# A change to a kernel

A Trainium2 kernel in raw Bass. Each change is traced through the code before it is run; then its result is given, and at the end why.

## The inputs

From the reference program:

~~~python
D_MODEL = 2048
BATCH = 1
SEQ = 512
DEPTH = 2
CHUNK = 64
EPS = 1e-6
NUM_BUCKETS = 32
MAX_DISTANCE = 1024
N_ATTN_HEADS = 16
A_HEADS = N_ATTN_HEADS
A_KV_HEADS = 4
A_HEAD_DIM = D_MODEL // 32
A_WIDTH = A_HEADS * A_HEAD_DIM
A_KV_WIDTH = A_KV_HEADS * A_HEAD_DIM
A_WINDOW = 128
B_HEADS = 4
B_QK_DIM = D_MODEL // 16
B_V_DIM = D_MODEL // 8
B_QK_WIDTH = B_HEADS * B_QK_DIM
B_V_WIDTH = B_HEADS * B_V_DIM
B_CONV = 4
C_HEADS = N_ATTN_HEADS
C_HEAD_DIM = D_MODEL // 16
C_WIDTH = C_HEADS * C_HEAD_DIM
C_LATENT = D_MODEL // 4
C_IDX_HEADS = 8
C_IDX_DIM = D_MODEL // 32
C_TOPK_MAX = 256
C_QUERY_BLOCK = 128
EVEN_WIDTHS = (A_WIDTH, A_KV_WIDTH, A_KV_WIDTH, A_WIDTH,
               B_QK_WIDTH, B_QK_WIDTH, B_V_WIDTH, B_HEADS, B_HEADS, B_V_WIDTH, B_V_WIDTH)
EVEN_IN = sum(EVEN_WIDTHS)
EVEN_OUT = A_WIDTH + B_V_WIDTH
ODD_WIDTHS = (C_WIDTH, C_LATENT, C_IDX_HEADS * C_IDX_DIM, C_IDX_DIM, C_IDX_HEADS, C_WIDTH)
ODD_IN = sum(ODD_WIDTHS)
def setup_inputs(seed: int = 0) -> dict:
    key = jax.random.key(seed)
    ks = jax.random.split(key, 24)
    ne = (DEPTH + 1) // 2
    no = DEPTH // 2
    f32 = jnp.float32
    def nrm(k, shape, scale):
        return jax.random.normal(k, shape, f32) * scale
    def gain(k, shape):
        return 1.0 + 0.02 * jax.random.normal(k, shape, f32)
    return {
        'x': nrm(ks[0], (BATCH, SEQ, D_MODEL), 1.0),
        'rel_bias': nrm(ks[1], (NUM_BUCKETS, N_ATTN_HEADS), 0.3),
        'norm_even': gain(ks[2], (ne, D_MODEL)),
        'w_in_even': nrm(ks[3], (ne, D_MODEL, EVEN_IN), D_MODEL ** -0.5),
        'a_q_norm': gain(ks[4], (ne, A_HEAD_DIM)),
        'a_k_norm': gain(ks[5], (ne, A_HEAD_DIM)),
        'a_sinks': nrm(ks[6], (ne, A_HEADS), 0.5),
        'b_conv_w': nrm(ks[7], (ne, B_CONV, 2 * B_QK_WIDTH), B_CONV ** -0.5),
        'b_conv_b': nrm(ks[8], (ne, 2 * B_QK_WIDTH), 0.02),
        'b_i_bias': nrm(ks[9], (ne, B_HEADS), 0.1),
        'b_f_bias': jnp.linspace(3.0, 6.0, B_HEADS, dtype=f32)[None, :] + nrm(ks[10], (ne, B_HEADS), 0.1),
        'b_out_norm': gain(ks[11], (ne, B_V_WIDTH)),
        'w_out_even': nrm(ks[12], (ne, EVEN_OUT, D_MODEL), EVEN_OUT ** -0.5),
        'norm_odd': gain(ks[13], (no, D_MODEL)),
        'w_in_odd': nrm(ks[14], (no, D_MODEL, ODD_IN), D_MODEL ** -0.5),
        'c_kv_norm': gain(ks[15], (no, C_LATENT)),
        'c_w_uk': nrm(ks[16], (no, C_LATENT, C_HEAD_DIM), C_LATENT ** -0.5),
        'c_w_uv': nrm(ks[17], (no, C_HEADS, C_LATENT, C_HEAD_DIM), C_LATENT ** -0.5),
        'c_q_norm': gain(ks[18], (no, C_HEAD_DIM)),
        'c_k_norm': gain(ks[19], (no, C_HEAD_DIM)),
        'w_out_odd': nrm(ks[20], (no, C_WIDTH, D_MODEL), C_WIDTH ** -0.5),
    }
def setup_inputs(seed=0):
    import zlib
    import numpy as np
    out = dict(_drawn_inputs(seed))
    spreads = {}
    factors = {'norm_even': 4.534,
     'a_q_norm': 8.0,
     'a_k_norm': 8.0,
     'a_sinks': 8.0,
     'b_conv_b': 8.0,
     'b_i_bias': 200.0,
     'b_out_norm': 7.924,
     'norm_odd': 4.739,
     'c_kv_norm': 8.0,
     'c_q_norm': 8.0,
     'c_k_norm': 8.0}
    for name, (base, spread) in spreads.items():
        noise = np.random.default_rng([zlib.crc32(name.encode()), seed]).standard_normal(out[name].shape)
        drawn = base * np.exp(spread * noise) if base else spread * noise
        out[name] = __import__('jax').numpy.asarray(drawn.astype(out[name].dtype))
    for name, factor in factors.items():
        out[name] = (out[name] * factor).astype(out[name].dtype)
    return out
~~~

## The kernel

This version passes the check below. Parts that the changes do not touch are left out, as marked.

~~~python
from contextlib import ExitStack
import numpy as np
import concourse.bass as bass
from concourse import mybir
F32 = mybir.dt.float32
F32R = mybir.dt.float32r
BF16 = mybir.dt.bfloat16
BYTES = {F32: 4, F32R: 4, BF16: 2}
ALU = mybir.AluOpType
ACT = mybir.ActivationFunctionType
AX = mybir.AxisListType.X
P = 128
D = 2048
T = 512
KT = D // P
# ... lines 16 to 21 stand in the diff
M_HEADS, M_QK, M_V = 4, 128, 256
C_HEADS, C_DIM, C_LAT, C_IH, C_ID, TOPK = 16, 128, 512, 8, 64, 128
LT = C_LAT // P
K0 = 0
GATES = 4
A0 = 5
M0 = A0 + 2 * A_PAIRS
E0 = M0 + 8 * M_HEADS
# ... lines 30 to 37 stand in the diff
def _cols(n):
    global NCOL
    NCOL += n
    return NCOL - n
G_EVEN = _cols(KT)
G_ODD = _cols(KT)
G_AQ = _cols(1)
G_AK = _cols(1)
G_LAT = _cols(LT)
G_CQ = _cols(1)
G_CK = _cols(1)
SINKS = _cols(8 * A_PAIRS)
# ... lines 50 to 54 left out
NBUCKET = 32
class Panel:
    def __init__(self, base, j=0, per=0):
        self.n = base + per * j
        self.slot = base % 2
        self.fills = base // 2 + (per // 2) * j + 1
        self.primed = not isinstance(self.n, int) or self.n >= 2
class OwnSteps:
    def __init__(self, eng, sem):
        self.eng, self.sem, self.base, self.k = eng, sem, 0, 0
    def mark(self, ins):
        ins.then_inc(self.sem, 1)
        self.k += 1
    def settle(self):
        self.eng.wait_ge(self.sem, self.base + self.k)
    def link(self, ins):
        self.mark(ins)
        self.settle()
    def enter(self, i, first, per):
        self.start = self.base + self.k
        self.base, self.k, self.per = self.start + (i - first) * per, 0, per
    def leave(self, count):
        assert self.k == self.per, (self.k, self.per)
        self.base, self.k = self.start + count * self.per, 0
# ... lines 79 to 96 left out
EVEN, ODD = Unit(True), Unit(False)
def trunk_program(nc, panels, xT, cols_in, const_src, onehot_in, rel_in, wuk_src, outT):
# ... lines 99 to 107 left out
    def zone(start):
        at = [start]
# ... lines 110 to 115 left out
        place.at = at
# ... lines 117 to 121 left out
    raw = [fixed(f"raw{i}", [P, KT, P]) for i in range(2)]
    wh = [fixed(f"wh{i}", [P, KT, P], F32R) for i in range(2)]
    wl = [fixed(f"wl{i}", [P, KT, P], F32R) for i in range(2)]
# ... lines 125 to 138 left out
    iwt = fixed("iwt", [P, TT, C_IH])
    v8 = fixed("v8", [P, 8])
    region = top[0]
# ... lines 142 to 184 left out
    zm.at[0] = early_end
# ... lines 186 to 196 left out
    zo = zone(region)
    V = zo("V", [P, TT, C_HEADS * C_DIM])
    kk = zo("kk", [P, T])
    q_c = zo("q_c", [P, T])
    zf_c = zo("zf_c", [P, T])
    s_o = zo.at[0]
    S_c = zo("S_c", [P, 1280])
    pt_o = zo.at[0]
# ... lines 205 to 207 left out
    sq_c = zo("sq_c", [P, T])
    mask_c = zo("mask_c", [P, 1280], BF16)
    th_c = os_c
    zq = zone(s_o)
    kfc = zq("kfc", [P, T])
    zq = zone(pt_o)
    ksqc = zq("ksqc", [P, T])
    krc = zq("krc", [P, T])
    zq = zone(region)
# ... lines 217 to 225 stand in the diff
    latf = zx("latf", [P, LT, T])
    sc = zx("sc", [P, 1152])
    wuk = zx("wuk", [P, LT, C_DIM])
    assert zx.at[0] <= xs_at + 4 * KT * T
    zt = zone(region)
# ... lines 231 to 235 left out
    SC_AT = {1: 0, 2: 256, 3: 640}
# ... lines 237 to 239 left out
    ones = const[:, ONES:ONES + P]
# ... lines 241 to 243 left out
    with ExitStack() as ctx:
        B = [ctx.enter_context(nc.psum_tensor(f"B{i}", [P, T], F32)) for i in range(8)]
        def sem(name):
            return ctx.enter_context(nc.semaphore(name))
        raw_in = [sem("raw_in0"), sem("raw_in1")]
        (hi_done, lo_done, mm_done, evac_done, h_hi, h_lo, const_in, tab_in, tab_mm, tab_sb, tab_out, toep_out,
         x_sq, x_ss, ss_mm, ss_rt, setup, identb_ok, rstd_ok) = map(sem, (
             "hi_done lo_done mm_done evac_done h_hi h_lo const_in tab_in tab_mm tab_sb tab_out toep_out "
             "x_sq x_ss ss_mm ss_rt setup identb_ok rstd_ok").split())
        x_in = [sem(f"x_in{i}") for i in range(4)]
        (ksq_ok, kss_mm, krt_ok, kd_ok, vT_mm, vA_ok, gate_f, gate_u, gate_a, acol_mm, acol_ok) = map(sem, (
            "ksq_ok kss_mm krt_ok kd_ok vT_mm vA_ok gate_f gate_u gate_a acol_mm acol_ok").split())
        (sq_ok, qss_mm, rtq_ok, lg_mm, bias_in, negm_ok, sk_ok, p_ok, pt_mm, pt_ok, pv_mm, os_ok, oT_mm, cat_ok,
         th_ok) = map(sem, ("sq_ok qss_mm rtq_ok lg_mm bias_in negm_ok sk_ok p_ok pt_mm pt_ok pv_mm os_ok oT_mm "
                            "cat_ok th_ok").split())
        (m_par, m_conv, m_cth, m_qk, m_bc, m_st, m_T, m_E, m_sel, m_P, m_vT, m_vA, m_gth, m_num, m_h, m_hsq, m_ss,
         m_rtk, m_cat, m_em) = map(sem, ("m_par m_conv m_cth m_qk m_bc m_st m_T m_E m_sel m_P m_vT m_vA m_gth m_num m_h "
                                   "m_hsq m_ss m_rtk m_cat m_em").split())
# ... lines 262 to 271 stand in the diff
        def pt_of(u, j):
            return 4 * j if u.even else 4 * A_PAIRS + ODD.banks * j
        block = ctx.enter_context(nc.Block())
        @block.sync
        def _(sp):
            def load(pn):
                if pn.primed:
                    sp.wait_ge(lo_done, pn.n - 1)
                sp.dma_start(raw[pn.slot][:, :, :].rearrange("p k c -> p (k c)"),
# ... lines 281 to 289 left out
            with sp.Fori(1, NPANEL // 2) as i:
# ... lines 291 to 293 left out
        def _(pool):
# ... lines 295 to 306 left out
            for c in range(1, 4):
                pool.wait_ge(x_sq, c + 1)
                pool.tensor_tensor(ss4[:, :, :], ss4[:, :, :], sq4[:, :, :], ALU.add).then_inc(x_ss, 1)
# ... lines 310 to 322 left out
            with pool.Fori(1, M_HEADS + 1) as made:
                pool.wait_ge(cat_ok, A_PAIRS)
                pool.wait_ge(m_E, made)
                for s in range(TT):
                    blk = E[:, EOFF[s]:EOFF[s] + P]
                    last = pool.affine_select(out=blk, in_=blk, pattern=[[1, P]], compare_op=ALU.is_ge, fill=0.0,
                                              base=0, channel_multiplier=-1)
# ... lines 330 to 337 left out
            def even_out(i, last=False):
                for s in range(2):
                    m = 2 * i + s
                    pool.wait_ge(evac_done, E0 + m + 1)
                    pool.dma_start(x1T[bass.ds(m, 1), :, :].rearrange("a p n -> p (a n)"),
                                   xs[:, bass.ds(m, 1), :].rearrange("p a n -> p (a n)")).then_inc(x1_out, 16)
# ... lines 344 to 346 left out
                    own.link(pool.tensor_tensor(ptmp[:, :], tile, tile, ALU.mult))
                    add = pool.tensor_tensor(ssum[:, :], ssum[:, :], ptmp[:, :], ALU.add)
                    add.then_inc(x1_ss, 1) if last and s else own.link(add)
            with pool.Fori(0, KT // 2 - 1) as i:
# ... lines 351 to 353 left out
            even_out(KT // 2 - 1, last=True)
            pool.wait_ge(x1_out, 16 * KT)
            pool.wait_ge(h_lo, 3 * KT)
            pool.dma_start(wuk[:, :, :], wuk_src).then_inc(wuk_in, 16)
            def load_bias_c(h):
# ... lines 359 to 364 stand in the diff
            pool.wait_ge(pv_mm, A_PAIRS + C_HEADS)
            load_res(x1T, 0, 0)
            load_res(x1T, 1, 1)
            def odd_out(i, last=False):
                for s in range(2):
# ... lines 370 to 375 left out
            with pool.Fori(0, KT // 2 - 1) as i:
# ... lines 377 to 381 left out
        def _(pe):
            def mm(out, lhsT, rhs, start=True, stop=True):
                return nc.tensor.matmul(out, lhsT, rhs, start=start, stop=stop)
            def main_panel(pn, conv=None, between=None):
                pe.wait_ge(lo_done, pn.n + 1)
                if pn.primed:
                    pe.wait_ge(evac_done, pn.n - 1)
                acc, w1, w2 = B[pn.slot], wh[pn.slot], wl[pn.slot]
                for k in range(KT):
                    if between and k in between:
                        between[k]()
                    if conv is not None:
                        pe.wait_ge(h_lo, KT * conv + k + 1)
                    mm(acc[:, :], w1[:, k, :], hh[:, k, :], k == 0, False)
                    mm(acc[:, :], w1[:, k, :], hl[:, k, :], False, False)
                    last = mm(acc[:, :], w2[:, k, :], hh[:, k, :], False, k == KT - 1)
                last.then_inc(mm_done, 1)
# ... lines 399 to 403 left out
            def logits(u, j):
                q, sq, k = (None, sq_a, kd) if u.even else (q_c, sq_c, kk)
                pe.wait_ge(sq_ok, u_of(u, j) + 1)
# ... lines 407 to 411 left out
                for b, t, h, w, bank, c, _ in u.blocks:
                    dst = B[bank][:, c:c + w]
# ... lines 414 to 418 left out
                    else:
                        mm(dst, q_c[:, t * P:(t + 1) * P], kk[:, 0:w], True, False)
                        mask = mask_c[:, ODD.blocks[t][6]:ODD.blocks[t][6] + w]
                    last = mm(dst, identb[:, :], mask, False, True)
                last.then_inc(lg_mm, 1)
            def transpose_weights(u, j):
                S = S_a if u.even else S_c
                pe.wait_ge(p_ok, u_of(u, j) + 1)
                n = len(u.pv)
                for i, (b, s, _) in enumerate(u.pv):
                    last = nc.tensor.transpose(B[2 + i // 4][:, (i % 4) * P:(i % 4 + 1) * P], S[:, s:s + P], ident)
                    if i % 4 == 3 or i == n - 1:
                        last.then_inc(pt_mm, 1)
            def weighted_values(u, j):
                PT, n = PT_a if u.even else PT_c, len(u.pv)
                for i, (b, _, vt) in enumerate(u.pv):
                    if i % 4 == 0:
                        pe.wait_ge(pt_ok, pt_of(u, j) + i // 4 + 1)
                    if u.even:
                        rhs = vA[:, vt, bass.ds((j // 2) * A_DIM, A_DIM)]
                    else:
                        rhs = V[:, vt, bass.ds(j * C_DIM, C_DIM)]
# ... lines 441 to 446 stand in the diff
            pe.wait_ge(const_in, 32)
            pe.wait_ge(tab_in, 32)
            mm(B[2][0:16, 0:512], rel_sb[:, :], once[:, 0:512])
            mm(B[3][0:16, 0:NREL - 512], rel_sb[:, :], once[:, 512:NREL]).then_inc(tab_mm, 1)
            def sum_squares():
                pe.wait_ge(x_ss, 3)
                for k in range(4):
                    last = mm(B[7][:, :], ones, ss4[:, k, :], k == 0, k == 3)
                last.then_inc(ss_mm, 1)
            main_panel(Panel(0), conv=0)
            main_panel(Panel(1), between={8: sum_squares})
            main_panel(Panel(2))
            for p in range(2):
                if p:
                    main_panel(Panel(3))
                pe.wait_ge(ksq_ok, p + 1)
                mm(B[2 + p][:, :], block1, ksq[p][:, :]).then_inc(kss_mm, 1)
            pe.wait_ge(evac_done, 3)
            transpose4(B[4], vf[0]).then_inc(vT_mm, 1)
            main_panel(Panel(4))
            pe.wait_ge(evac_done, 4)
            transpose4(B[5], vf[1]).then_inc(vT_mm, 1)
            def gate_columns():
                pe.wait_ge(gate_a, 1)
                for t in range(TT):
                    last = nc.tensor.transpose(B[7][:, 4 * t:4 * t + 4], ga[:, t * P:(t + 1) * P], ident[0:4, 0:4])
                last.then_inc(acol_mm, 1)
            main_panel(Panel(5))
            main_panel(Panel(6), between={8: gate_columns})
            pe.wait_ge(kd_ok, 2)
            pe.wait_ge(setup, 1)
            pe.wait_ge(identb_ok, 1)
# ... lines 479 to 500 stand in the diff
                    pe.wait_ge(gate_a, 2)
                mm(B[5][:, :], selcur[:, :], rows[:, 0, :])
                mm(B[6][:, :], selcur[:, :], rows[:, 1, :]).then_inc(m_bc, 1)
                pe.wait_ge(m_qk, 2 * h + 2)
                for s, (bank, c) in enumerate([(2, 0), (3, 0), (4, 0), (3, 384)]):
                    last = mm(B[bank][:, c:c + T - s * P], ks[:, s * P:(s + 1) * P], qs[:, s * P:T])
                last.then_inc(m_st, 1)
                main_panel(pn[3])
                if first:
                    pe.wait_ge(cat_ok, A_PAIRS)
                pe.wait_ge(evac_done, pn[2].n + 1)
                transpose4(B[7], mvf[0]).then_inc(m_vT, 1)
                main_panel(pn[4])
# ... lines 514 to 516 left out
                main_panel(pn[5])
# ... lines 518 to 532 left out
                main_panel(pn[7], between={2: head_squares})
            head(0, first=True)
            with pe.Fori(1, M_HEADS) as h:
                head(h)
            main_panel(Panel(E0), conv=1)
            main_panel(Panel(E0 + 1))
            with pe.Fori(1, KT // 2) as i:
                main_panel(Panel(E0, i, 2))
                main_panel(Panel(E0 + 1, i, 2))
            main_panel(Panel(IKW), conv=2)
            pe.wait_ge(x1_ss, 1)
            mm(B[7][:, :], ones, ssum[:, :]).then_inc(ss_mm, 1)
            main_panel(Panel(IKW + 1))
            main_panel(Panel(IKW + 2))
            pe.wait_ge(evac_done, IKW + 1)
            pe.wait_ge(ss_rt, 2)
            for t in range(TT):
                last = nc.tensor.transpose(B[7][:, C_IH * t:C_IH * (t + 1)], iwf[:, t * P:(t + 1) * P],
                                           ident[0:C_IH, 0:C_IH])
            last.then_inc(iw_mm, 1)
# ... lines 553 to 579 stand in the diff
                if g == 0:
                    pe.wait_ge(latl_ok, LT)
                    pe.wait_ge(evac_done, U0)
                    pe.wait_ge(rl_ok, 3 * C_IH)
                if g >= 2:
                    pe.wait_ge(evac_done, pn.n - 1)
                w1 = wh[pn.slot][:, :, :].rearrange("p (c a) n -> p c (a n)", c=LT)
                w2 = wl[pn.slot][:, :, :].rearrange("p (c a) n -> p c (a n)", c=LT)
                for t in range(TT):
                    dst = B[4 * (g % 2) + t][:, :]
                    tok = slice(t * P, (t + 1) * P)
                    for c in range(LT):
                        mm(dst, lath[:, c, tok], w1[:, c, :], c == 0, False)
                        mm(dst, lath[:, c, tok], w2[:, c, :], False, False)
                        last = mm(dst, latl[:, c, tok], w1[:, c, :], False, c == LT - 1)
                last.then_inc(mm_done, 1)
            pe.wait_ge(wuk_in, 16)
            pe.wait_ge(evac_done, U0 + 3)
# ... lines 598 to 608 stand in the diff
            with pe.Fori(1, C_HEADS) as j:
                unit(ODD, O0, j)
            main_panel(Panel(F0), conv=3, between={
                13: lambda: transpose_weights(ODD, C_HEADS - 1),
                14: lambda: weighted_values(ODD, C_HEADS - 1),
                15: lambda: outputs(ODD, C_HEADS - 1)})
            main_panel(Panel(F0 + 1))
            with pe.Fori(1, KT // 2) as i:
                main_panel(Panel(F0, i, 2))
                main_panel(Panel(F0 + 1, i, 2))
        @block.scalar
        def _(act):
            own = OwnSteps(act, act_own)
            A = nc.scalar.activation
            def split_hi(pn):
                act.wait_ge(raw_in[pn.slot], 16 * pn.fills)
                if pn.primed:
                    act.wait_ge(mm_done, pn.n - 1)
                A(wh[pn.slot][:, :, :], raw[pn.slot][:, :, :], ACT.Copy).then_inc(hi_done, 1)
            def act_hi(k, gain=None):
                A(hh[:, k, :], xs[:, k, :], ACT.Copy, scale=col(gain + k) if gain is not None else 1.0)\
                    .then_inc(h_hi, 1)
# ... lines 631 to 636 stand in the diff
                    A(sq_a[0:64, :], qm[0:64, 0, :], ACT.Square)
# ... lines 638 to 645 stand in the diff
                    act.wait_ge(pt_mm, pt_of(u, j) + i + 1)
                    w = min(T, P * len(u.pv) - i * T)
                    A(PT[:, i * T:i * T + w], B[2 + i][:, 0:w], ACT.Copy).then_inc(pt_ok, 1)
            def after_z(u, j, last=False):
                base = (A0 if u.even else O0) + 1
# ... lines 651 to 654 left out
                if not last:
                    split_hi(Panel(base + 2, j, 2))
                else:
                    for k in range(KT - 1):
                        act.wait_ge(cat_ok, A_PAIRS + k + 1)
                        act_hi(k)
                act.wait_ge(evac_done, Panel(base, j, 2).n + 1)
# ... lines 662 to 672 left out
            for c in range(4):
# ... lines 674 to 678 left out
                A((sq4 if c else ss4)[:, :, :], xs[:, 4 * c:4 * c + 4, :], ACT.Square).then_inc(x_sq, 1)
# ... lines 680 to 688 left out
            for p in range(2):
                split_hi(Panel(2 + p))
                act.wait_ge(evac_done, p + 1)
                A(ksq[p][:, :], kf[p][:, :], ACT.Square).then_inc(ksq_ok, 1)
# ... lines 693 to 705 left out
            A(gu[:, :], gu[:, :], ACT.Ln, bias=ones[0:4, 0:1]).then_inc(gate_u, 1)
# ... lines 707 to 714 left out
            def head(h, first=False, last=False):
                pn = [Panel(M0 + u, h, 8) for u in range(10)]
                def ahead(u):
                    act.wait_ge(mm_done, pn[u].n + 1)
                    split_hi(pn[u + 2])
# ... lines 720 to 785 left out
            def ahead(n):
                act.wait_ge(mm_done, n + 1)
                split_hi(Panel(n + 2))
            act.wait_ge(ss_mm, 2)
            A(rt_tmp[:, :], B[7][:, :], ACT.Sqrt, bias=epsc[:, :], scale=1.0 / D).then_inc(ss_rt, 1)
            for n in range(IKW, IKW + 3):
                ahead(n)
            act.wait_ge(iw_mm, 1)
            A(iwt[:, :, :].rearrange("p t h -> p (t h)"), B[7][:, 0:TT * C_IH], ACT.Copy,
              scale=float(C_IH) ** -0.5).then_inc(iw_ok, 1)
            for n in range(IKW + 3, CKV):
                ahead(n)
            done = 0
            def relu_scores(t):
# ... lines 800 to 829 stand in the diff
            with act.Fori(1, C_HEADS - 1) as j:
                after_q(ODD, j)
                after_z(ODD, j)
            after_q(ODD, C_HEADS - 1)
            after_z(ODD, C_HEADS - 1, last=True)
            move_blocks(ODD, C_HEADS - 1)
            act.wait_ge(cat_ok, A_PAIRS + KT)
            act_hi(KT - 1)
            split_hi(Panel(F0 + 1))
            with act.Fori(0, KT // 2 - 1) as i:
# ... lines 840 to 843 left out
        def _(dve):
            own = OwnSteps(dve, dve_own)
            V_ = nc.vector
            def split_lo(pn):
                dve.wait_ge(hi_done, pn.n + 1)
                V_.tensor_tensor(wl[pn.slot][:, :, :], raw[pn.slot][:, :, :], wh[pn.slot][:, :, :].bitcast(F32),
                                 ALU.subtract).then_inc(lo_done, 1)
            def evac(pn, out, rows_=slice(0, P), out_rows=None):
                dve.wait_ge(mm_done, pn.n + 1)
                return V_.tensor_tensor(out, B[pn.slot][rows_, :], rstd[rows_, :], ALU.mult)
            def act_lo(k, phase, gain=None):
                dve.wait_ge(h_hi, KT * phase + k + 1)
                hi = hh[:, k, :].bitcast(F32)
                if gain is None:
                    ins = V_.tensor_tensor(hl[:, k, :], xs[:, k, :], hi, ALU.subtract)
                else:
                    ins = V_.scalar_tensor_tensor(hl[:, k, :], xs[:, k, :], col(gain + k), hi, ALU.mult, ALU.subtract)
                ins.then_inc(h_lo, 1)
            def after_q(u, j, first=False):
                base = A0 if u.even else O0
                pn = Panel(base, j, 2)
                if u.even:
                    evac(pn, qm[0:64, 0, :], slice(0, 64))
                    evac(pn, qm[64:128, 1, :], slice(64, 128)).then_inc(evac_done, 1)
                else:
                    evac(pn, q_c[:, :]).then_inc(evac_done, 1)
                split_lo(Panel(base + 2, j, 2))
                if not first:
                    normalise(u, j - 1)
            def normalise(u, j):
                n, OS = u.nb, os_a if u.even else os_c
                dve.wait_ge(p_ok, u_of(u, j) + 1)
                tot = sums
                if u.even:
                    own.link(V_.tensor_tensor(esink[:, 0:n], sums[:, 0:n], esink[:, 0:n], ALU.add))
                    tot = esink
                own.link(V_.reciprocal(rinv[:, 0:n], tot[:, 0:n]))
                dve.wait_ge(pv_mm, u_of(u, j) + 1)
                V_.tensor_tensor(OS[:, :].rearrange("p (b d) -> p b d", b=n),
                                 B[6][:, :].rearrange("p (b d) -> p b d", b=n),
                                 rinv[:, 0:n].unsqueeze(2).to_broadcast([P, n, u.ow]), ALU.mult).then_inc(os_ok, 1)
            def gate_out(u, j):
                dve.wait_ge(oT_mm, u_of(u, j) + 1)
                V_.scalar_tensor_tensor(xs[:, bass.ds(j, 1), :].rearrange("p a n -> p (a n)"), B[7][:, :], 0.5,
                                        (sz_a if u.even else zf_c)[:, :], ALU.mult, ALU.mult).then_inc(cat_ok, 1)
            def after_z(u, j, first=False, last=False):
                base = (A0 if u.even else O0) + 1
# ... lines 891 to 897 left out
                evac(Panel(base, j, 2), zf[:, :]).then_inc(evac_done, 1)
# ... lines 899 to 909 left out
                if u.even:
# ... lines 911 to 915 left out
                    V_.tensor_tensor(sink_arg[:, :], negm[:, :], ns, ALU.subtract).then_inc(sk_ok, 1)
# ... lines 917 to 940 left out
            for p in range(2):
                evac(Panel(p), kf[p][:, :]).then_inc(evac_done, 1)
                split_lo(Panel(2 + p))
            for p in range(2):
                evac(Panel(2 + p), vf[p][:, :]).then_inc(evac_done, 1)
# ... lines 946 to 957 left out
            evac(Panel(GATES), gf[:, :], slice(32, 36)).then_inc(evac_done, 1)
# ... lines 959 to 962 left out
            V_.tensor_scalar(gf[:, :], gf[:, :], cols[0:4, F_BIAS:F_BIAS + 1], None, ALU.add).then_inc(gate_f, 1)
# ... lines 964 to 967 left out
            V_.tensor_tensor(ga[:, :], gi[:, :], gb[:, :], ALU.subtract).then_inc(gate_a, 1)
            dve.wait_ge(gate_a, 1)
            own.link(V_.tensor_tensor_scan(rows[:, 0, :], ga[:, :], ga[:, :], 0.0, ALU.max, ALU.max))
            V_.tensor_tensor(rows[:, 1, :], gb[:, :], rows[:, 0, :], ALU.add).then_inc(gate_a, 1)
            after_q(EVEN, 0, first=True)
            dve.wait_ge(acol_mm, 1)
            after_z(EVEN, 0, first=True)
            with dve.Fori(1, A_PAIRS) as j:
                own.enter(j, 1, EVEN_STEPS)
                after_q(EVEN, j)
                after_z(EVEN, j)
            own.leave(A_PAIRS - 1)
            def head(h, first=False, last=False):
                pn = [Panel(M0 + u, h, 8) for u in range(10)]
                if first:
                    dve.wait_ge(acol_ok, 1)
                own.mark(V_.tensor_copy(hp[:, :], cols[:, bass.ds(M_PAR + 12 * h, 12)]))
                own.mark(V_.tensor_copy(acur[:, :], acol[:, bass.ds(TT * h, TT)]))
                V_.tensor_copy(selcur[:, :], const[0:4, bass.ds(SEL + P * h, P)]).then_inc(m_par, 1)
                if first:
                    own.mark(V_.memset(cx[:, 0:3], 0.0))
                own.settle()
# ... lines 990 to 997 stand in the diff
                    for tap in range(3):
                        ins = V_.scalar_tensor_tensor(cy[:, :], cx[:, tap:tap + T], hp[:, 4 * u + tap:4 * u + tap + 1],
                                                      cy[:, :], ALU.mult, ALU.add)
# ... lines 1001 to 1006 stand in the diff
                for s in range(TT):
                    ins = V_.tensor_scalar(Tm[:, EOFF[s]:EOFF[s] + T - s * P], B[5][:, s * P:T], acur[:, s:s + 1], 0.0,
                                           ALU.subtract, ALU.max)
                ins.then_inc(m_T, 1)
                evac(pn[3], mvf[1][:, :]).then_inc(evac_done, 1)
                split_lo(pn[5])
                dve.wait_ge(m_st, h + 1)
                dve.wait_ge(m_sel, h + 1)
                for s, (bank, c) in enumerate([(2, 0), (3, 0), (4, 0), (3, 384)]):
                    w = T - s * P
                    e = E[:, EOFF[s]:EOFF[s] + w]
                    ins = V_.scalar_tensor_tensor(e, B[bank][:, c:c + w], 0.25 * float(M_QK) ** -0.5, e,
                                                  ALU.mult, ALU.mult)
                ins.then_inc(m_P, 1)
                for v in range(2):
                    if v:
                        dve.wait_ge(m_gth, 4 * h + 1)
                    evac(pn[4 + v], ogf[:, :]).then_inc(evac_done, 1)
                    split_lo(pn[6 + v])
# ... lines 1026 to 1030 left out
                for w in range(2):
                    ins = V_.tensor_tensor(hn[w][:, :], B[2 + w][:, :], dd[:, :], ALU.mult)
                    own.mark(ins) if w == 0 else ins.then_inc(m_h, 1)
                for v in range(2):
                    if v == 0:
                        dve.wait_ge(m_gth, 4 * h + 2)
                    evac(pn[6 + v], ogf[:, :]).then_inc(evac_done, 1)
# ... lines 1038 to 1052 left out
                    V_.scalar_tensor_tensor(xs[:, bass.ds(A_PAIRS + 2 * h + v, 1), :].rearrange("p a n -> p (a n)"),
                                            hn[v][:, :], 0.25, G[v][:, :], ALU.mult, ALU.mult).then_inc(m_cat, 1)
# ... lines 1055 to 1063 left out
            def even_out(i, last=False):
                for s in range(2):
# ... lines 1066 to 1068 left out
                    V_.tensor_tensor(xs[:, bass.ds(2 * i + s, 1), :].rearrange("p a n -> p (a n)"), B[pn.slot][:, :],
                                     res[s][:, :], ALU.add).then_inc(evac_done, 1)
                    if not (last and s):
                        split_lo(Panel(E0 + 2 + s, i, 2))
            with dve.Fori(0, KT // 2 - 1) as i:
# ... lines 1074 to 1077 left out
            split_lo(Panel(IKW + 1))
            dve.wait_ge(ss_rt, 2)
            V_.reciprocal(rstd[:, :], rt_tmp[:, :]).then_inc(rstd_ok, 1)
            dve.wait_ge(rstd_ok, 1)
            own.mark(evac(Panel(IKW), ik[0:64, :], slice(0, 64)))
            own.mark(evac(Panel(IKW), ik[64:128, :], slice(0, 64)))
            evac(Panel(IKW), iwf[:, :], slice(64, 72)).then_inc(evac_done, 1)
            split_lo(Panel(IKW + 2))
# ... lines 1086 to 1133 stand in the diff
                V_.scalar_tensor_tensor(latf[:, c, :], latf[:, c, :], col(G_LAT + c), latr[:, :], ALU.mult, ALU.mult)\
                    .then_inc(lat_ok, 1)
            for c in range(LT):
# ... lines 1137 to 1158 stand in the diff
                .then_inc(kk_ok, 1)
            after_z(ODD, 0, first=True)
            with dve.Fori(1, C_HEADS - 1) as j:
                own.enter(j, 1, ODD_STEPS)
                after_q(ODD, j)
                after_z(ODD, j)
            own.leave(C_HEADS - 2)
            after_q(ODD, C_HEADS - 1)
            after_z(ODD, C_HEADS - 1, last=True)
            for k in range(6, KT - 1):
                act_lo(k, 3)
            normalise(ODD, C_HEADS - 1)
            gate_out(ODD, C_HEADS - 1)
            act_lo(KT - 1, 3)
            split_lo(Panel(F0 + 1))
            def odd_out(i, last=False):
                for s in range(2):
# ... lines 1176 to 1180 left out
                    V_.tensor_tensor(yt[s][:, :], B[pn.slot][:, :], res[s][:, :], ALU.add).then_inc(evac_done, 1)
# ... lines 1182 to 1190 left out
def buckets():
    rel = np.arange(NREL) - (T - 1)
    half, exact = NBUCKET // 2, NBUCKET // 4
# ... lines 1194 to 1197 left out
def kernel(**inputs):
# ... lines 1199 to 1202 left out
    def columns(w, c, n=P):
        return w[:, c:c + n].reshape(KT, P, n).transpose(1, 0, 2)
    we, wo = a["w_in_even"][0], a["w_in_odd"][0]
    panels = np.zeros((NPANEL, P, KT * P), f32)
    def put(n, block):
        panels[n].reshape(P, KT, P)[:, :, :block.shape[2]] = block
    for i in range(4):
        put(K0 + i, columns(we, 1024 + P * i))
    put(GATES, columns(we, 4608, 4))
    panels[GATES].reshape(P, KT, P)[:, :, 32:36] = columns(we, 4612, 4)
    for j in range(A_PAIRS):
        put(A0 + 2 * j, columns(we, P * j))
        put(A0 + 2 * j + 1, columns(we, 1536 + P * j))
    for h in range(M_HEADS):
        for u, c in enumerate([2560 + P * h, 3072 + P * h, 3584 + 256 * h, 3712 + 256 * h, 4616 + 256 * h,
                               4744 + 256 * h, 5640 + 256 * h, 5768 + 256 * h]):
            put(M0 + 8 * h + u, columns(we, c))
    iq_c = 2048 + 512
    ik_c = iq_c + C_IH * C_ID
    cz_c = ik_c + C_ID + C_IH
    put(IKW, columns(wo, ik_c, C_ID + C_IH))
    for i in range(4):
        put(IQ0 + i, columns(wo, iq_c + P * i))
        put(CKV + i, columns(wo, 2048 + P * i))
# ... lines 1227 to 1233 stand in the diff
        put(F0 + m, columns(a["w_out_odd"][0], P * m))
    cols = np.zeros((P, NCOL), f32)
    cols[:, G_EVEN:G_EVEN + KT] = a["norm_even"][0].reshape(KT, P).T
    cols[:, G_ODD:G_ODD + KT] = a["norm_odd"][0].reshape(KT, P).T
    cols[:, G_AQ] = np.concatenate([a["a_q_norm"][0]] * 2)
    cols[:, G_AK] = np.concatenate([a["a_k_norm"][0]] * 2)
    cols[:, G_LAT:G_LAT + LT] = a["c_kv_norm"][0].reshape(LT, P).T
    cols[:, G_CQ] = a["c_q_norm"][0]
    cols[:, G_CK] = a["c_k_norm"][0]
    sinks = np.broadcast_to(a["a_sinks"][0].reshape(A_PAIRS, 1, 2), (A_PAIRS, TT, 2))
    cols[:, SINKS:SINKS + 8 * A_PAIRS] = sinks.reshape(1, -1)
# ... lines 1245 to 1279 left out
~~~

## The check

Each version is built for the chip and then run in the instruction-level simulator with its race detector on. The run must end, and the outputs must be finite and agree with the reference within bounds. A version can fail by a data race, a semaphore race, a deadlock, NaN or inf, wrong values, a read of memory that it has not written, or a refusal by the build. The simulator fills memory that was never written with NaN and refuses most reads of bytes that still belong to an earlier tile. The race detector takes semaphore waits and drains, with what follows from them, as order. Queue order serves between TensorE's matmuls and transposes, except in the row-tile case below; on another engine it does not order a compute instruction's write after an earlier compute instruction's read, whatever the distance. It also counts as data races, when nothing orders them, two engines on one PSUM bank and 32-partition quadrant, reads included; two matmuls from different row tiles of one tiling mode into one bank and quadrant; and two Pool instructions in which different Q7 cores both read or both write the same 16 partitions, the cores being counted from each operand's start partition. A wait on an engine's compute instruction covers its earlier compute instructions. Most reads of SBUF or PSUM bytes last written under another tensor's name are refused, padding included.

## Change 1, to the kernel above

~~~diff
--- before.py
+++ after.py
@@ -16,6 +16,7 @@
 TT = T // P
 EPS = 1e-6
 NEG = -1e30
+UNROLL = 4
 TAKEN = -3e38
 FUTURE = -1e38
 A_DIM, A_PAIRS, A_KV = 64, 8, 4
@@ -30,8 +31,9 @@
 IKW = E0 + KT
 IQ0 = IKW + 1
 CKV = IQ0 + 4
-U0 = CKV + LT
-O0 = U0 + 4
+Q0 = CKV + LT
+U0 = Q0 + 1
+O0 = U0 + 3
 F0 = O0 + 2 * C_HEADS
 NPANEL = F0 + KT
 NCOL = 0
@@ -217,9 +219,10 @@
     iq = zq("iq", [P, TT, T])
     ik = zq("ik", [P, T])
     iwf = zq("iwf", [C_IH, T])
-    rl = [zq(f"rl{i}", [P, T]) for i in range(2)]
+    rl = [zq(f"rl{i}", [P, T]) for i in range(4)]
     latsq = zq("latsq", [P, LT, T])
     latr = zq("latr", [P, T])
+    assert zq.at[0] <= region + 4 * TT * C_HEADS * C_DIM
     zx = zone(xs_at)
     lath = zx("lath", [P, LT, T], F32R)
     latl = zx("latl", [P, LT, T], F32R)
@@ -262,10 +265,12 @@
         res_in = [sem("res_in0"), sem("res_in1")]
         x1_out = sem("x1_out")
         y_out = [sem("y_out0"), sem("y_out1")]
-        (iw_mm, iw_ok, isc_mm, rl_ok, rl_used, lsq_ok, lss_mm, lrt_ok, lat_ok, lath_ok, latl_ok, ck_mm, ckf_ok,
+        (iw_mm, iw_ok, isc_mm, rl_ok, rl_used, rl_used3, lsq_ok, lss_mm, lrt_ok, lat_ok, lath_ok, latl_ok, ck_mm, ckf_ok,
          cksq_ok, ckss_mm, ckrt_ok, kk_ok, mask_ok, x1_ss, wuk_in) = map(sem, (
-             "iw_mm iw_ok isc_mm rl_ok rl_used lsq_ok lss_mm lrt_ok lat_ok lath_ok latl_ok ck_mm ckf_ok "
+             "iw_mm iw_ok isc_mm rl_ok rl_used rl_used3 lsq_ok lss_mm lrt_ok lat_ok lath_ok latl_ok ck_mm ckf_ok "
              "cksq_ok ckss_mm ckrt_ok kk_ok mask_ok x1_ss wuk_in").split())
+        found8 = [sem(f"found8_{r}") for r in range(UNROLL)]
+        taken8 = [sem(f"taken8_{r}") for r in range(UNROLL)]
         dve_own, act_own, pool_own = sem("dve_own"), sem("act_own"), sem("pool_own")
         def u_of(u, j):
             return j if u.even else A_PAIRS + j
@@ -359,6 +364,23 @@
                 pool.dma_start(bias_c[:, 0, :], toep_d[bass.ds(h, 1), :, :].rearrange("a p n -> p (a n)"))\
                     .then_inc(bias_in, 16)
             load_bias_c(0)
+            pool.wait_ge(iw_ok, 1)
+            t = TT - 1
+            dst = sc[:, SC_AT[t]:SC_AT[t] + T]
+            for h in range(C_IH):
+                pool.wait_ge(rl_ok, C_IH * 2 + h + 1)
+                r = rl[h % 4][:, :]
+                if h == 0:
+                    pool.tensor_scalar(dst, r, iwt[:, t, h:h + 1], None, ALU.mult).then_inc(rl_used3, 1)
+                else:
+                    own.link(pool.tensor_scalar(r, r, iwt[:, t, h:h + 1], None, ALU.mult))
+                    pool.tensor_tensor(dst, dst, r, ALU.add).then_inc(rl_used3, 1)
+                pool.wait_ge(rl_used3, h + 1)
+            pool.wait_ge(lo_done, U0)
+            for n in range(U0, O0 + 3):
+                pool.wait_ge(hi_done, n + 1)
+                pool.tensor_tensor(wl[n % 2][:, :, :], raw[n % 2][:, :, :], wh[n % 2][:, :, :].bitcast(F32),
+                                   ALU.subtract).then_inc(lo_done, 1)
             with pool.Fori(1, C_HEADS) as h:
                 pool.wait_ge(negm_ok, A_PAIRS + h)
                 load_bias_c(h)
@@ -441,6 +463,9 @@
                     last = mm(B[6][:, b * u.ow:(b + 1) * u.ow], PT[:, i * P:(i + 1) * P], rhs,
                               i == 0 or u.pv[i - 1][0] != b, i == n - 1 or u.pv[i + 1][0] != b)
                 last.then_inc(pv_mm, 1)
+            def rest_of_unit(u, j):
+                return {0: lambda: transpose_weights(u, j), 6: lambda: weighted_values(u, j),
+                        12: lambda: outputs(u, j)}
             def outputs(u, j):
                 pe.wait_ge(os_ok, u_of(u, j) + 1)
                 transpose4(B[7], os_a if u.even else os_c).then_inc(oT_mm, 1)
@@ -479,22 +504,16 @@
             pe.wait_ge(vA_ok, 2)
             logits(EVEN, 0)
             def unit(u, base, j):
-                main_panel(Panel(base, j, 2), between={13: lambda: transpose_weights(u, j - 1)})
-                weighted_values(u, j - 1)
-                main_panel(Panel(base + 1, j, 2), between={7: lambda: outputs(u, j - 1)})
+                main_panel(Panel(base, j, 2))
+                main_panel(Panel(base + 1, j, 2), between=rest_of_unit(u, j - 1))
                 logits(u, j)
             pe.wait_ge(acol_ok, 1)
             with pe.Fori(1, A_PAIRS) as j:
                 unit(EVEN, A0, j)
             def head(h, first=False):
                 pn = [Panel(M0 + u, h, 8) for u in range(8)]
-                if first:
-                    main_panel(pn[0], between={13: lambda: transpose_weights(EVEN, A_PAIRS - 1)})
-                    weighted_values(EVEN, A_PAIRS - 1)
-                    main_panel(pn[1], between={7: lambda: outputs(EVEN, A_PAIRS - 1)})
-                else:
-                    main_panel(pn[0])
-                    main_panel(pn[1])
+                main_panel(pn[0])
+                main_panel(pn[1], between=rest_of_unit(EVEN, A_PAIRS - 1) if first else None)
                 main_panel(pn[2])
                 pe.wait_ge(m_par, h + 1)
                 if first:
@@ -553,27 +572,25 @@
             main_panel(Panel(IKW + 3))
             main_panel(Panel(IKW + 4))
             done = 0
-            def index_scores(t):
+            def index_scores(t, half):
                 nonlocal done
                 pe.wait_ge(evac_done, IQ0 + 4)
                 w = P * (t + 1)
-                for h in range(C_IH):
+                for h in range(4 * half, 4 * half + 4):
                     if done >= 4:
                         pe.wait_ge(rl_ok, done - 3)
                     r = slice(64 * (h % 2), 64 * (h % 2) + 64)
                     mm(B[2 + done % 4][:, 0:w], iq[r, h // 2, t * P:(t + 1) * P], ik[r, 0:w]).then_inc(isc_mm, 1)
                     done += 1
-            main_panel(Panel(CKV))
-            index_scores(1)
-            main_panel(Panel(CKV + 1))
-            index_scores(2)
-            main_panel(Panel(CKV + 2))
-            index_scores(3)
+            for c in range(3):
+                main_panel(Panel(CKV + c), between={5: lambda: index_scores(c + 1, 0),
+                                                    11: lambda: index_scores(c + 1, 1)})
             main_panel(Panel(CKV + 3))
             pe.wait_ge(lsq_ok, LT)
             for c in range(LT):
                 last = mm(B[6][:, :], ones, latsq[:, c, :], c == 0, c == LT - 1)
             last.then_inc(lss_mm, 1)
+            main_panel(Panel(Q0))
             for g in range(4):
                 pn = Panel(U0 + g)
                 pe.wait_ge(lo_done, pn.n + 1)
@@ -598,11 +615,11 @@
             for c in range(LT):
                 last = mm(B[2][:, :], wuk[:, c, :], latf[:, c, :], c == 0, c == LT - 1)
             last.then_inc(ck_mm, 1)
-            main_panel(Panel(O0))
-            pe.wait_ge(cksq_ok, 1)
-            mm(B[3][:, :], ones, ksqc[:, :]).then_inc(ckss_mm, 1)
-            main_panel(Panel(O0 + 1))
-            pe.wait_ge(evac_done, O0)
+            def key_squares():
+                pe.wait_ge(cksq_ok, 1)
+                mm(B[3][:, :], ones, ksqc[:, :]).then_inc(ckss_mm, 1)
+            main_panel(Panel(O0 + 1), between={6: key_squares})
+            pe.wait_ge(evac_done, O0 + 1)
             pe.wait_ge(kk_ok, 1)
             pe.wait_ge(mask_ok, 1)
             logits(ODD, 0)
@@ -631,6 +648,8 @@
             def after_q(u, j, first=False, lookahead=True):
                 pn = Panel(A0 if u.even else O0, j, 2)
                 act.wait_ge(mm_done, pn.n + 1)
+                if not first:
+                    move_blocks(u, j - 1)
                 split_hi(Panel((A0 if u.even else O0) + 2, j, 2))
                 act.wait_ge(evac_done, pn.n + 1)
                 if u.even:
@@ -638,8 +657,6 @@
                     A(sq_a[64:128, :], qm[64:128, 1, :], ACT.Square).then_inc(sq_ok, 1)
                 else:
                     A(sq_c[:, :], q_c[:, :], ACT.Square).then_inc(sq_ok, 1)
-                if not first:
-                    move_blocks(u, j - 1)
             def move_blocks(u, j):
                 PT = PT_a if u.even else PT_c
                 for i in range(u.banks):
@@ -800,30 +817,37 @@
                 nonlocal done
                 for h in range(C_IH):
                     act.wait_ge(isc_mm, done + 1)
-                    if done >= 2:
-                        act.wait_ge(rl_used, done - 1)
-                    A(rl[done % 2][:, 0:P * (t + 1)], B[2 + done % 4][:, 0:P * (t + 1)], ACT.Relu,
+                    if done >= 2 * C_IH + 4:
+                        act.wait_ge(rl_used3, h - 3)
+                    elif done >= 4:
+                        act.wait_ge(rl_used, done - 3)
+                    A(rl[done % 4][:, 0:P * (t + 1)], B[2 + done % 4][:, 0:P * (t + 1)], ACT.Relu,
                       scale=float(C_ID) ** -0.5).then_inc(rl_ok, 1)
                     done += 1
+            relu_scores(1)
             for c in range(LT):
                 ahead(CKV + c)
                 act.wait_ge(evac_done, CKV + c + 1)
                 A(latsq[:, c, :], latf[:, c, :], ACT.Square).then_inc(lsq_ok, 1)
-                if c < 3:
-                    relu_scores(c + 1)
+                if c < 2:
+                    relu_scores(c + 2)
             act.wait_ge(lss_mm, 1)
             A(latr[:, :], B[6][:, :], ACT.Sqrt, bias=epsc[:, :], scale=1.0 / C_LAT).then_inc(lrt_ok, 1)
             for c in range(LT):
                 act.wait_ge(lat_ok, c + 1)
                 A(lath[:, c, :], latf[:, c, :], ACT.Copy).then_inc(lath_ok, 1)
+            ahead(Q0)
+            act.wait_ge(evac_done, Q0 + 1)
+            A(sq_c[:, :], q_c[:, :], ACT.Square).then_inc(sq_ok, 1)
             for g in range(4):
                 ahead(U0 + g)
+                if g == 0:
+                    act.wait_ge(rl_used3, C_IH)
                 for t in range(TT):
                     ins = A(V[:, t, g * T:(g + 1) * T], B[4 * (g % 2) + t][:, :], ACT.Copy)
                 ins.then_inc(evac_done, 1)
             act.wait_ge(ckf_ok, 1)
             A(ksqc[:, :], kfc[:, :], ACT.Square).then_inc(cksq_ok, 1)
-            after_q(ODD, 0, first=True)
             act.wait_ge(ckss_mm, 1)
             A(krc[:, :], B[3][:, :], ACT.Sqrt, bias=epsc[:, :], scale=1.0 / C_DIM).then_inc(ckrt_ok, 1)
             after_z(ODD, 0)
@@ -990,8 +1014,8 @@
                 for u, dst in ((0, qs), (1, ks)):
                     evac(pn[u], cx[:, 3:3 + T]).then_inc(evac_done, 1)
                     split_lo(pn[u + 2])
-                    if first:
-                        normalise(EVEN, A_PAIRS - 1) if u == 0 else gate_out(EVEN, A_PAIRS - 1)
+                    if first and u == 1:
+                        gate_out(EVEN, A_PAIRS - 1)
                     dve.wait_ge(evac_done, pn[u].n + 1)
                     own.link(V_.tensor_scalar(cy[:, :], cx[:, 3:3 + T], hp[:, 4 * u + 3:4 * u + 4],
                                               hp[:, 8 + u:9 + u], ALU.mult, ALU.add))
@@ -1001,6 +1025,8 @@
                         own.link(ins) if tap < 2 else ins.then_inc(m_conv, 1)
                     dve.wait_ge(m_cth, 2 * h + u + 1)
                     V_.scalar_tensor_tensor(dst[:, :], cth[:, :], 1.0, cy[:, :], ALU.add, ALU.mult).then_inc(m_qk, 1)
+                    if first and u == 0:
+                        normalise(EVEN, A_PAIRS - 1)
                 evac(pn[2], mvf[0][:, :]).then_inc(evac_done, 1)
                 split_lo(pn[4])
                 dve.wait_ge(m_bc, h + 1)
@@ -1086,48 +1112,60 @@
             for p in range(4):
                 evac(Panel(IQ0 + p), iq[:, p, :]).then_inc(evac_done, 1)
                 split_lo(Panel(IQ0 + p + 2))
-            dve.wait_ge(iw_ok, 1)
-            done = 0
             def add_scores(t):
-                nonlocal done
                 w, at = P * (t + 1), SC_AT[t]
                 dst = sc[:, at:at + w]
                 for h in range(C_IH):
+                    done = C_IH * (t - 1) + h
                     dve.wait_ge(rl_ok, done + 1)
-                    src = rl[done % 2][:, 0:w]
+                    src = rl[done % 4][:, 0:w]
                     if h == 0:
                         V_.tensor_scalar(dst, src, iwt[:, t, h:h + 1], None, ALU.mult).then_inc(rl_used, 1)
                     else:
                         V_.scalar_tensor_tensor(dst, src, iwt[:, t, h:h + 1], dst, ALU.mult, ALU.add)\
                             .then_inc(rl_used, 1)
-                    done += 1
-                    dve.wait_ge(rl_used, done)
-                own.link(V_.memset(sc[0:64, at + w - 64:at + w], FUTURE))
+                    dve.wait_ge(rl_used, done + 1)
             def take(t, rounds):
                 w, at = P * (t + 1), SC_AT[t]
                 dst = sc[:, at:at + w]
-                first = own.base + own.k + 1
-                with dve.Fori(first, first + 2 * rounds, 2) as found:
-                    V_.max(v8[:, :], dst).then_inc(dve_own, 1)
-                    dve.wait_ge(rl_used, C_IH * t)
-                    dve.wait_ge(dve_own, found)
-                    V_.match_replace(dst, v8[:, :], dst, TAKEN).then_inc(dve_own, 1)
-                    dve.wait_ge(dve_own, found + 1)
-                own.k += 2 * rounds
+                nonlocal bodies
+                own.settle()
+                with dve.Fori(bodies + 1, bodies + 1 + rounds // UNROLL) as n:
+                    for r in range(UNROLL):
+                        if r:
+                            dve.wait_ge(*scored[t])
+                            dve.wait_ge(taken8[r - 1], n)
+                        V_.max(v8[:, :], dst).then_inc(found8[r], 1)
+                        dve.wait_ge(*scored[t])
+                        dve.wait_ge(found8[r], n)
+                        V_.match_replace(dst, v8[:, :], dst, TAKEN).then_inc(taken8[r], 1)
+                    dve.wait_ge(taken8[UNROLL - 1], n)
+                bodies += rounds // UNROLL
+            bodies = 0
+            scored = {1: (rl_used, C_IH), 2: (rl_used, 2 * C_IH), 3: (rl_used3, C_IH)}
+            def hide_future(t):
+                end = SC_AT[t] + P * (t + 1)
+                dve.wait_ge(*scored[t])
+                own.link(V_.memset(sc[0:64, end - 64:end], FUTURE))
             def make_mask(t):
                 w, at = P * (t + 1), SC_AT[t]
                 c = ODD.blocks[t][6]
                 return V_.tensor_scalar(mask_c[:, c:c + w], sc[:, at:at + w], TAKEN * 0.9, NEG, ALU.is_gt, ALU.mult)
+            dve.wait_ge(iw_ok, 1)
+            dve.wait_ge(x1_out, 16 * KT)
+            dve.wait_ge(h_lo, 3 * KT)
+            add_scores(1)
+            hide_future(1)
             for c in range(LT):
+                evac(Panel(CKV + c), latf[:, c, :]).then_inc(evac_done, 1)
+                if c < 3:
+                    split_lo(Panel(CKV + c + 2))
+                if c < 3:
+                    take(1, [4, 4, 8][c])
                 if c == 0:
-                    dve.wait_ge(x1_out, 16 * KT)
-                    dve.wait_ge(h_lo, 3 * KT)
-                evac(Panel(CKV + c), latf[:, c, :]).then_inc(evac_done, 1)
-                split_lo(Panel(CKV + c + 2))
-                if c < 3:
-                    add_scores(c + 1)
-                for t, r in [[], [(1, 10)], [(1, 6)], [(2, 6)]][c]:
-                    take(t, r)
+                    add_scores(2)
+                    hide_future(2)
+            take(2, 4)
             dve.wait_ge(lrt_ok, 1)
             own.link(V_.reciprocal(latr[:, :], latr[:, :]))
             for c in range(LT):
@@ -1137,22 +1175,20 @@
                 dve.wait_ge(lath_ok, c + 1)
                 V_.tensor_tensor(latl[:, c, :], latf[:, c, :], lath[:, c, :].bitcast(F32), ALU.subtract)\
                     .then_inc(latl_ok, 1)
-            rounds = [[(2, 10)], [(3, 6)], [(3, 6)], [(3, 4)]]
-            for g in range(4):
-                for t, r in rounds[g]:
-                    take(t, r)
-                split_lo(Panel(U0 + g + 2))
-                if g == 3:
-                    dve.wait_ge(ck_mm, 1)
-                    V_.tensor_copy(kfc[:, :], B[2][:, :]).then_inc(ckf_ok, 1)
-            dve.wait_ge(evac_done, O0)
+            evac(Panel(Q0), q_c[:, :]).then_inc(evac_done, 1)
+            take(2, 12)
+            hide_future(3)
+            take(3, 16)
+            dve.wait_ge(ck_mm, 1)
+            V_.tensor_copy(kfc[:, :], B[2][:, :]).then_inc(ckf_ok, 1)
+            dve.wait_ge(evac_done, O0 + 1)
+            dve.wait_ge(lo_done, O0 + 3)
             own.mark(V_.memset(mask_c[:, 0:P], 0.0))
             own.settle()
             own.mark(V_.memset(mask_c[0:64, 64:128], NEG))
             for t in range(1, TT):
                 ins = make_mask(t)
                 own.mark(ins) if t < TT - 1 else ins.then_inc(mask_ok, 1)
-            after_q(ODD, 0, first=True)
             dve.wait_ge(ckrt_ok, 1)
             own.link(V_.reciprocal(krc[:, :], krc[:, :]))
             V_.scalar_tensor_tensor(kk[:, :], kfc[:, :], kgain[:, 1:2], krc[:, :], ALU.mult, ALU.mult)\
@@ -1227,7 +1263,7 @@
         uv = a["c_w_uv"][0][4 * i:4 * i + 4].reshape(4, LT, P, C_DIM)
         panels[U0 + i] = uv.transpose(2, 1, 0, 3).reshape(P, KT * P)
     for h in range(C_HEADS):
-        put(O0 + 2 * h, columns(wo, P * h))
+        put(O0 + 2 * h if h else Q0, columns(wo, P * h))
         put(O0 + 2 * h + 1, columns(wo, cz_c + P * h))
     for m in range(KT):
         put(E0 + m, columns(a["w_out_even"][0], P * m))
~~~

### Trace

1. Hunks in order, no judgement.
   - Constants: UNROLL = 4. Q0 is inserted, U0 = Q0+1, O0 = U0+3.
   - Zone `zq`: four `rl` tiles, `latsq`/`latr` shifted, an assert.
   - Semaphores: `rl_used3`, `found8[4]`, `taken8[4]`.
   - Pool: sums the t=3 index scores into `sc` and writes `wl` for panels U0..O0+2.
   - PE: `rest_of_unit` at k=0/6/12 of the z panel and in head 0; index scores split into halves; panel Q0; `key_squares`.
   - Act: `move_blocks` moves ahead of `split_hi`; relu waits; early `sq_c`.
   - DVE: `normalise(EVEN,7)` later in head 0; new `take`, `hide_future`; early `q_c`; mask waits.
   - Host: head 0's query columns go to panel Q0.

2. Panel numbers. A0=5, M0=21, E0=53, IKW=69, IQ0=70, CKV=74, Q0=78, U0=79, O0=82, F0=114, NPANEL=130. The V panels are 79..82, so U0+3 equals O0. `put(O0 + 2 * h if h else Q0, ...)` leaves 82 to V, and O0+1=83 is z of head 0. No panel is written twice or left empty.

3. Space. `iq` 8192 + `ik` 2048 + `iwf` 2048 + four `rl` 8192 + `latsq` 8192 + `latr` 2048 = 30720 bytes, against 32768 in the assert. The printed semaphores come to about 108, under the 256 on the core, of which some are reserved.

4. Who splits each panel's high part? `ahead(CKV+c)` gives 76..79, `ahead(Q0)` gives 80, and `ahead(U0+g)` gives 81..84. `after_z(ODD, 0)` then gives 85. The sequence has no gap.

5. Who splits the low part? DVE gives 72..75 in the IQ loop and 76..78 at c<3. Pool gives 79..84 after `pool.wait_ge(lo_done, U0)`, that is 79 increments. DVE's next increment, panel 85, follows `dve.wait_ge(lo_done, O0 + 3)` = 85. The two incrementers of `lo_done` never overlap.
   Is Pool's overwrite of `wl[n % 2]` safe? For n=81, hi_done 82 comes from Act after mm_done 80, and PE took lo_done 80 before that, so panel 79 was both written and consumed. SBUF operands on Pool are legal.

6. `rl` slots. For t=1 and t=2, Act at done=4 waits rl_used 1, and at done=19 waits rl_used 16. For t=3, done=20 gives h=4 and waits rl_used3 1, the release of `rl[0]` by Pool's h=0. At done=23 it waits 4. Pool's `rl[h % 4]` matches (16+h)%4. The in-place multiply is settled by `own.link`, and the add by `pool.wait_ge(rl_used3, h + 1)`. `iwt` is covered by iw_ok. `sc` overlays `xs`, and Pool has already waited x1_out 256 and h_lo 48. DVE makes the same two waits before `add_scores(1)`.

7. Can that stretch deadlock? PE is inside panel 74 (lo 74 comes from DVE at p=2). At k=5 it issues four score matmuls, and at k=11 it waits rl_ok 1..4. Act runs `relu_scores(1)` first, and DVE adds before `evac(CKV)`. Then panel 75 needs evac_done 74 and lo_done 76, both already there. Panel 76 needs lo 76, from DVE at c=0. Its scores wait rl_ok 13 upward, served by `relu_scores(2)`. The lambdas read `c` inside the same trip, so t is 1, 2, 3. Every wait looks backward.

8. `take`. Rounds: t=1 gets 4+4+8=16, t=2 gets 4+12=16, t=3 gets 16, and 16*8 = 128 = TOPK. Body numbers run 1, 2, 3-4, 5, 6-8, 9-12, and each semaphore rises once per body. First trip: max, found8[0]>=1, replace, taken8[0]>=1 before r=1. The body ends on taken8[3]>=n, so rewriting `v8` is ordered after its reader. The memset is settled by `own.settle()`. For t=3, `hide_future(3)` waits rl_used3 8, after Pool's last add. `bodies` is bound in the enclosing function, so `nonlocal` is valid.

9. Q0 and V banks. Panel 78 accumulates in B0 and DVE evacuates it to `q_c`, evac_done 79. V group 0 writes B0..B3 after `evac_done, U0` = 79 and rl_ok 24. Group 1 writes B4..B7 after latl_ok, hence after Act read B6. Group 2 waits 80, group 3 waits 81. `ck` in B2 waits 82, and so does panel 83 in B1. Act writes V over `rl` only after `rl_used3` 8; PE's latl_ok wait covers `latr` and `latsq`. Act's first evac increment follows its wait on 79. DVE's next follows `evac_done, O0 + 1` = 83, so that semaphore keeps a single order.

10. `key_squares` at k=6 of panel 83 waits cksq_ok. Act reaches it after V group 3 and ckf_ok, which DVE gives after `take(3, 16)`. That needs only Pool's scores. Pool then waits hi_done 85, from `ahead(82)` after mm_done 83, which is V group 3. No cycle. Logits 0 wait 83, kk_ok and mask_ok, so B2 and B3 have been read.

11. Attention units, trip j. PE finishes q_j and starts z_j, whose splits come from trip j-1. At k=0 it transposes after p_ok. Act then moves blocks, gives pt_ok, splits q_{j+1} and squares. DVE gets hi_done, splits and normalises after pv_mm (k=6); os_ok serves k=12. Is Act's move stuck behind anything of z_j's end? No, it needs only mm_done of q_j and pt_mm. Logits j overwrite the transpose banks after sq_ok, which now follows the moves in Act's stream, and a wait on a compute instruction covers that engine's earlier compute instructions. B6 and B7 are protected by os_ok, which DVE issues after `gate_out(j-2)`.

12. Head 0. The transposes and weighted values of pair 7 now run in panel 22, while DVE already writes `cx`, `cy` and `qs` after mm_done 22. Do these share bytes with `S_a`, `PT_a` or `os_a`? The layout lines around `zm.at[0] = early_end` are left out, so this stays open. The dependencies do not cycle: DVE finishes u=0's convolution, then normalises on pv_mm, and PE's k=12 waits os_ok. Act's head lines are left out too; its move had to precede panel 22's completion before, and still can. `m_bc` writes B6 after os_ok.

13. Early `q_c` and `sq_c` lie beyond V and outside the `kfc`/`ksqc`/`krc` overlays as printed. `mask_c` is written after evac_done 83. `own` step counts inside `enter`/`leave` are unchanged.

14. Weighing. No printed line yields a fault. The riskiest new printed access is Pool's `wl` and `lo_done` work shared with DVE, closed by `dve.wait_ge(lo_done, O0 + 3)` and Pool's own wait on U0. The leftover risk is an overlay race in head 0 between the convolution buffers and pair 7's weights, in lines not printed. The forecast is a pass.

Verdict before the run: it passes the check (chance of passing: 75 in 100).

### Result

The version passed the check.

## Why change 1 passed

A near version deadlocked:

~~~text
DeadlockException: Deadlock detected!
simulate(): machine quiescent with 44 timeline(s) still parked — deadlock:
  core 0 I-2664: parked on SemWait { wait: SyncWait { sync_type: semaphore, id: 179, ant_name: Some("rl_ok"), wait_mode: sem_ge_imm, wait_value: Some(5), wait_reg: None }, receive_overhead_ns: 29 }
  core 0 I-348: parked on SemWait { wait: SyncWait { sync_type: semaphore, id: 179, ant_name: Some("rl_ok"), wait_mode: sem_ge_imm, wait_value: Some(17), wait_reg: None }, receive_overhead_ns: 35 }
~~~

From that version to this one (the hunks that bear on the fault; 3 others are left out):

~~~diff
--- before.py
+++ after.py
@@ -1147,16 +1153,17 @@
                 return V_.tensor_scalar(mask_c[:, c:c + w], sc[:, at:at + w], TAKEN * 0.9, NEG, ALU.is_gt, ALU.mult)
             dve.wait_ge(iw_ok, 1)
+            dve.wait_ge(x1_out, 16 * KT)
+            dve.wait_ge(h_lo, 3 * KT)
+            add_scores(1)
+            hide_future(1)
             for c in range(LT):
-                if c == 0:
-                    dve.wait_ge(x1_out, 16 * KT)
-                    dve.wait_ge(h_lo, 3 * KT)
                 evac(Panel(CKV + c), latf[:, c, :]).then_inc(evac_done, 1)
                 if c < 3:
                     split_lo(Panel(CKV + c + 2))
-                if c < 2:
-                    add_scores(c + 1)
-                    hide_future(c + 1)
                 if c < 3:
-                    take(1 + c // 2, 8)
+                    take(1, [4, 4, 8][c])
+                if c == 0:
+                    add_scores(2)
+                    hide_future(2)
             take(2, 4)
             dve.wait_ge(lrt_ok, 1)
~~~

The easiest place to break is the four-slot score ring. Act runs `relu_scores(1)` before `ahead(CKV)`. Its fifth relu (done=4) waits `rl_used` 1, which only DVE's `add_scores(1)` gives. DVE's `split_lo(Panel(CKV + 2))` waits `hi_done` 77, which only Act's `ahead(CKV)` gives. Here `add_scores(1)` stands before the `for c in range(LT)` loop, so the eight t=1 scores drain through the four slots, Act reaches `ahead(CKV)`, and `hi_done` 77 comes. `add_scores(2)` follows the c=0 split, matching Act's `relu_scores(2)` after its own c=0 `ahead`.

The near version had `add_scores(c + 1)` after `evac` and `split_lo`. PE could finish panel 74, since its second half waits only `rl_ok` 1 to 4. DVE then stopped at `hi_done` 77 and Act at `rl_used` 1, with `rl_ok` at 4. The message fits: the wait for 5 is likely PE's done=8 score in panel 75, and the wait for 17 is likely Pool's `C_IH * 2 + h + 1` at h=0. Both are victims; the Act and DVE waits are not among the lines printed. In the kernel before the change, Act called `relu_scores(c + 1)` after `ahead(CKV + c)`, so the old DVE order agreed with it. The rule comes from the code: each engine issues its waits in program order, and two engines must not each stand at a wait that only the other's later instructions can meet.

On a chip. No chip run of this version is shown, and a pass in the simulator leaves that open.

The trace in hindsight. The forecast was right. Step 7 decided it with "Act runs `relu_scores(1)` first, and DVE adds before `evac(CKV)`", the order that keeps Act and DVE apart, though it never names the `hi_done` 77 wait that would close the cycle. Step 7 is false in one part: "Its scores wait rl_ok 13 upward, served by `relu_scores(2)`". Panel 76 waits 13 to 20, and 17 to 20 come from `relu_scores(3)`. It names panel 75's start but skips its scores, which wait `rl_ok` 5 to 12. Step 6 puts done=19 under t=1 and t=2; it is h=3 of t=3, though its wait for `rl_used` 16 is right.
Step 14 ranked the Pool split as riskiest; the near run points to the score ring instead. Step 12 rested on left-out layout and Act lines, and step 11's `gate_out(j-2)` order on left-out lines. The pass settles the overlay doubt for the simulator only.

To carry over. When one engine's ring-filling block is moved ahead of the step that feeds another engine, check that the other engine drains the ring before it waits for that step, tracing the first fill that needs a freed slot.
